# A change to a kernel

A Trainium2 kernel in Tile. Each change is traced through the code before it is run; then its result is given, and at the end why.

## The inputs

From the reference program:

~~~python
D_MODEL = 2048
BATCH = 1
SEQ = 512
DEPTH = 1
DEC_BATCH = 8
DEC_SEQ = 1
PAST_LEN = 2048
PAGE_SIZE = 128
N_META = 16
HEAD_DIM = 64
N_Q_HEADS = 16
N_KV_HEADS = 4
Q_PER_KV = N_Q_HEADS // N_KV_HEADS
ATTN_WIDTH = N_Q_HEADS * HEAD_DIM
KV_WIDTH = N_KV_HEADS * HEAD_DIM
WINDOW = 128
BLOCK = 128
ROPE_THETA = 10000.0
SSM_WIDTH = D_MODEL // 2
SSM_GROUP = 16
N_SSM_GROUPS = SSM_WIDTH // SSM_GROUP
SSM_STATE = 64
EPS = 1e-6
Q_END = ATTN_WIDTH
K_END = Q_END + KV_WIDTH
V_END = K_END + KV_WIDTH
ZA_END = V_END + ATTN_WIDTH
U_END = ZA_END + SSM_WIDTH
ZS_END = U_END + SSM_WIDTH
GA_END = ZS_END + D_MODEL
IN_WIDTH = GA_END + D_MODEL
IN_SPLITS = (Q_END, K_END, V_END, ZA_END, U_END, ZS_END, GA_END)
kernel_name = "hybrid_swa_sink_s5_meta_decode_step"
~~~

The reference program's inputs, by name, type and shape:

~~~text
x_prompt: float32 [1, 512, 2048]
x_sample: float32 [8, 1, 2048]
cache_win_k: float32 [1, 8, 128, 4, 64]
cache_win_v: float32 [1, 8, 128, 4, 64]
cache_meta_k: float32 [1, 8, 16, 4, 64]
cache_meta_v: float32 [1, 8, 16, 4, 64]
state_ssm_re: float32 [1, 8, 64, 64]
state_ssm_im: float32 [1, 8, 64, 64]
meta_tokens: float32 [16, 2048]
norm_gain: float32 [1, 2048]
w_in: float32 [1, 2048, 8704]
q_norm_gain: float32 [1, 64]
k_norm_gain: float32 [1, 64]
sinks: float32 [1, 16]
a_re: float32 [1, 64, 64]
a_im: float32 [1, 64, 64]
log_dt: float32 [1, 64]
b_re: float32 [1, 64, 64, 16]
b_im: float32 [1, 64, 64, 16]
c_re: float32 [1, 64, 16, 64]
c_im: float32 [1, 64, 16, 64]
d_skip: float32 [1, 1024]
w_glu: float32 [1, 1024, 1024]
b_glu: float32 [1, 1024]
w_attn_out: float32 [1, 1024, 2048]
w_ssm_out: float32 [1, 1024, 2048]
w_out: float32 [1, 2048, 2048]
~~~

## The kernel

This version passes the check below. Parts that the changes do not touch are left out, as marked.

~~~python
import math
from contextlib import ExitStack
import numpy as np
import concourse.bass as bass
import concourse.tile as tile
from concourse import mybir
F32 = mybir.dt.float32
F32R = mybir.dt.float32r
I32 = mybir.dt.int32
AF = mybir.ActivationFunctionType
ALU = mybir.AluOpType
AX = mybir.AxisListType
P = 128
L = 66
NB = 2
NC = 132
CH = 268
# ... lines 18 to 69 left out
        self.free, self.spots, self.at = [[f, 0] for f in flats], dict(spots), {}
# ... lines 71 to 76 left out
    def tile(self, shape, dt, name=None):
        n = int(np.prod(shape[1:]))
        if name not in self.at:
            spot = self.spots.get(name)
            if spot:
                base, o = spot
                if base not in self.at:
                    self.at[base] = self.take(self.spots[base, "size"])
                self.at[name] = self.at[base][:, o:]
            else:
                self.at[name] = self.take(n)
        t = self.at[name][:, 0:n]
        return shaped(t if dt == F32 else t.bitcast(dt), shape[1:])
def spots():
    r, o = {("early", "size"): 704, ("prod", "size"): 512, ("late", "size"): 192, ("pow", "size"): 192}, 0
    for nm, n in (("ex_c", 32), ("ex_k", 32), ("ex_r", 32), ("ex_q", 32), ("ex_i", 32), ("sc_n", 64), ("sc_k", 64), ("sc_r", 64),
                  ("sc_s", 64), ("sc_q", 64), ("f_g", 64), ("f_n", 32), ("st32", 32), ("st64", 64), ("m2", 32)):
# ... lines 94 to 96 left out
    for nm, o in (("c96_1", 0), ("c96_2", 192), ("ct1", 0), ("ct2", 256), ("fts", 0)):
        r[nm] = ("prod", o)
    for nm, o in (("Z", 0), ("zc", 64), ("zc2", 128)):
# ... lines 100 to 105 left out
    for nm, sh in KEPT:
# ... lines 107 to 111 left out
def ssm_prep(nc, K, tmp, psum, dram, R, ident, a_prm, later):
# ... lines 113 to 122 left out
    for _ in range(7):
# ... lines 124 to 199 left out
    def powers(tab, z, cnt, tag):
        v.memset(tab[:, 0, :, 0], 1.0)
        v.memset(tab[:, 1, :, 0], 0.0)
        zs = [z]
# ... lines 204 to 224 left out
    zs = yield from powers(T6, z, 6, "za")
# ... lines 226 to 236 left out
    for _ in range(8):
# ... lines 238 to 240 left out
    with later():
# ... lines 242 to 247 left out
    FD = dram.tile([8, 32, P], F32, name="FD")
# ... lines 249 to 269 left out
def ssm_consts(nc, pool, dram, R, D, ub, a_bT, a_bN, a_cT, e32, d_skip, later, free):
# ... lines 271 to 303 left out
    while not free():
# ... lines 305 to 328 left out
    with later():
# ... lines 330 to 338 left out
    kD = dram.tile([P, P], F32, name="kD4", bufs=2)
# ... lines 340 to 376 left out
def ssm_block(nc, pool, R, D, ub, y_out, later):
    v = nc.vector
    U, T = R["U"][ub % 2], R["T"][ub % 2]
    w = pool.tile([P, NB, 4, 2, L], F32, name="w", bufs=1)
    H = R["H"]
# ... lines 382 to 390 left out
    with later():
# ... lines 392 to 443 left out
    with later():
# ... lines 445 to 474 left out
def rsqrt_dve(nc, pool, out, v_, shape, tag, end="t", iters=3):
# ... lines 476 to 478 left out
    v.tensor_scalar(out=oi, in0=vi, scalar1=1, scalar2=None, op0=ALU.arith_shift_right)
    v.tensor_scalar(out=oi, in0=oi, scalar1=-1.0, scalar2=1597463007.0, op0=ALU.mult, op1=ALU.add)
    for _ in range(iters):
        v.tensor_tensor(out=t, in0=v_, in1=out, op=ALU.mult)
        v.scalar_tensor_tensor(out=t, in0=t, scalar=-0.5, in1=out, op0=ALU.mult, op1=ALU.mult)
# ... lines 484 to 491 stand in the diff
        nc.gpsimd.dma_start(out=x[:, :, cols], in_=src)
        for bl in (slice(0, 2), slice(4, 12)):
            nc.gpsimd.dma_start(out=sw[:, bl, cols], in_=swap[:, bl])
        for e in range(2):
            half = slice(64 * e, 64 * e + 64)
            for dst, r, w in ((rb[half, 4:12, cols], rq, 260), (rb[half, 0:2, cols], rk, CH)):
                s = r[e::2, c * w + w - 4:c * w + w]
                nc.gpsimd.dma_start(out=dst, in_=s.unsqueeze(0).to_broadcast([64] + list(s.shape)))
        yield 0.0
    for _ in range(6):
        yield None
    for dst, bl, n in ((qs, slice(4, 12), 0), (kvs[:, 0:2], slice(0, 2), 2)):
        v.tensor_scalar(out=dst, in0=x[:, bl], scalar1=smc[:, n:n + 1], scalar2=smc[:, 4:5], op0=ALU.mult, op1=ALU.mult)
        v.tensor_scalar(out=sw[:, bl], in0=sw[:, bl], scalar1=smc[:, n + 1:n + 2], scalar2=smc[:, 5:6], op0=ALU.mult,
                        op1=ALU.mult)
        v.tensor_tensor(out=dst, in0=dst, in1=sw[:, bl], op=ALU.add)
        v.tensor_tensor(out=dst, in0=dst, in1=rb[:, bl], op=ALU.mult)
    v.tensor_copy(out=kvs[:, 2:4], in_=x[:, 2:4])
    yield 2.0
    yield None
    with later():
        nc.tensor.transpose(out=ps[0:64, 0:128], in_=qs.rearrange("p b s -> p (b s)"), identity=idn)
# ... lines 514 to 521 stand in the diff
    kD = dram.tile([2, 8, 2, P], F32, name="kD")
    for b in range(8):
        nc.gpsimd.dma_start(out=qD[:, b], in_=qt[8 * b:8 * b + 8])
    for i in range(2):
        for b in range(2):
            nc.gpsimd.dma_start(out=kD[i, :, b], in_=kt[16 * i + 8 * b:16 * i + 8 * b + 8])
# ... lines 528 to 534 stand in the diff
    for r in range(4):
        nc.gpsimd.dma_start(out=vn[r::4], in_=kD[1].rearrange("s b (e d) -> (s b e) d", e=2))
    NK, CK = 144, 9
# ... lines 538 to 565 stand in the diff
    v.scalar_tensor_tensor(out=m[:, 0:1], in0=m[:, 0:1], scalar=0.125, in1=sk, op0=ALU.mult, op1=ALU.max)
    v.tensor_scalar(out=m[:, 1:2], in0=m[:, 0:1], scalar1=-1.0, scalar2=None, op0=ALU.mult)
    yield 0.5
    nc.scalar.activation(out=s, in_=s, func=AF.Exp, bias=m[:, 1:2], scale=0.125, accum_out=m[:, 2:3])
    nc.scalar.activation(out=m[:, 3:4], in_=sk, func=AF.Exp, bias=m[:, 1:2])
    yield None
# ... lines 572 to 578 stand in the diff
    oD = dram.tile([P, 64], F32, name="oD")
    nc.gpsimd.dma_start(out=oD, in_=o)
    yield 0.5
    return oD
class Attn:
    def __init__(self, nc, pool, psum, dram, C, oT, gates, raw, rk, rq, later):
        self.nc, self.pool, self.psum, self.dram, self.C, self.oT = nc, pool, psum, dram, C, oT
# ... lines 586 to 595 left out
        self.held, self.later = None, later
    def load(self, i, W, row):
        nc, pool = self.nc, self.pool
        cs = slice(CH - W, CH)
        t = pool.tile([P, 2, 2, W], F32, name="sbw")
        for k in range(2):
            nc.sync.dma_start(out=t[:, k], in_=self.raw[i][k][:, :, cs])
        sb, sw = t[:, 0], t[:, 1]
        rb = pool.tile([P, 2 * W], F32, name="rb")
        for e in range(2):
            nc.sync.dma_start(out=rb[64 * e:64 * e + 64], in_=row(e).unsqueeze(0).to_broadcast([64, 2 * W]))
        return sb, sw, rb
    def load_q(self, kv):
        self.pre = [self.load(4 + n, 260, lambda h: self.rq[2 * n + h]) for n in (2 * kv, 2 * kv + 1)]
    def rope(self, parts, W, g, gs, blocks=False):
        v, C = self.nc.vector, self.C
        sb, sw, rb = parts
        cs = slice(CH - W, CH)
        v.scalar_tensor_tensor(out=sb, in0=sb, scalar=g, in1=C["cos"][:, :, cs], op0=ALU.mult, op1=ALU.mult)
        v.scalar_tensor_tensor(out=sw, in0=sw, scalar=gs, in1=C["sin"][:, :, cs], op0=ALU.mult, op1=ALU.mult)
        yield 1.2
        v.tensor_tensor(out=sb, in0=sb, in1=sw, op=ALU.add)
        rb = rb.rearrange("p (c w) -> p c w", c=2)
        if blocks:
            o = sw.rearrange("p c w -> p (c w)")[:, 0:512]
            for c in range(2):
                x, y = (t[:, c, 0:256].rearrange("p (s b i) -> p b s i", s=2, b=4) for t in (sb, rb))
                v.tensor_tensor(out=o.rearrange("p (b c s i) -> p c b s i", b=4, c=2, s=2)[:, c], in0=x, in1=y, op=ALU.mult)
            sb = o
        else:
            v.tensor_tensor(out=sb, in0=sb, in1=rb, op=ALU.mult)
        yield 1.3
        return sb
    def keys(self, k_out):
        nc, v = self.nc, self.nc.vector
        rows = [self.load(e, CH, lambda h: self.rk[2 * e + h]) for e in range(2)]
        yield None
        for e in range(2):
            sb = yield from self.rope(rows[e], CH, self.C["kg"], self.C["kgs"])
            nc.sync.dma_start(out=k_out[e], in_=sb)
            for h in range(2):
                kv, own = 2 * e + h, slice(64 * h, 64 * h + 64)
# ... lines 638 to 642 left out
                T = [sb[own, c, 8:264].rearrange("p (s b i) -> p b s i", s=2, b=4) for c in range(2)]
                KH, KL = self.KH[kv], self.KL[kv]
# ... lines 645 to 652 left out
    def values(self, e):
        nc, pool = self.nc, self.pool
        sb = pool.tile([P, 2, CH], F32, name="sv")
# ... lines 656 to 665 left out
        with self.later():
            ps, pm = (self.psum.tile([P, 512], F32, name=n) for n in ("tr", "wg"))
            for b in range(4):
                nc.tensor.transpose(out=ps[:, 128 * b:128 * b + 128], in_=vb[:, b], identity=self.C["idn"])
            nc.tensor.transpose(out=pm[0:64, 0:128], in_=mt.rearrange("p r c i -> p (r c i)"), identity=self.C["idn"])
# ... lines 671 to 674 left out
    def queries(self, kv):
        nc, v = self.nc, self.nc.vector
        for j in range(2):
            sb = yield from self.rope(self.pre[j], 260, self.C["qg"], self.C["qgs"], True)
            for h in range(2):
# ... lines 680 to 682 left out
                qv = q.rearrange("p b x -> p (b x)")
                nc.scalar.copy(out=qv[hi], in_=src)
                v.tensor_tensor(out=qv[lo], in0=src, in1=qv[hi].bitcast(F32), op=ALU.subtract)
                self.QT[(kv, 2 * j + h)] = q
                yield 0.7
    def scores(self, kv, b):
        nc, pool, v, C = self.nc, self.pool, self.nc.vector, self.C
        KH = self.KH[kv].rearrange("p b k -> p (b k)")
        KL = self.KL[kv].rearrange("p b k -> p (b k)")
        k0 = 144 * (b - 1) + 16 if b else 0
        S = pool.tile([P, 4, 145], F32, name="S")
        nc.gpsimd.tensor_copy(out=S[:, :, 144], in_=C["sink"][:, 4 * kv:4 * kv + 4])
        for j in range(2):
            ps = self.psum.tile([P, 2, 512], F32, name="aux")
            for e in range(2):
                q = self.QT[(kv, 2 * j + e)][:, b]
# ... lines 699 to 702 left out
            nc.scalar.copy(out=S[:, r, 0:144], in_=ps[:, :, off:off + 144])
            prev = ps[:, :, 0:128] if b else C["neg"].unsqueeze(2).to_broadcast([P, 2, P])
            v.copy_predicated(out=S[:, r, 16:144], mask=bc(C["mprev"], 1, 2), data=prev)
        return S
    def softmax(self, kv, S):
        nc, pool, v, C = self.nc, self.pool, self.nc.vector, self.C
        m = pool.tile([P, 4], F32, name="m")
        v.tensor_reduce(out=m, in_=S, axis=AX.X, op=ALU.max)
        v.tensor_scalar(out=m, in0=m, scalar1=-0.125, scalar2=None, op0=ALU.mult)
        den = pool.tile([P, 4], F32, name="den")
        for r in range(4):
            nc.scalar.activation(out=S[:, r], in_=S[:, r], func=AF.Exp, bias=m[:, r:r + 1], scale=0.125,
# ... lines 715 to 718 left out
        for r in range(4):
            nc.scalar.activation(out=Pn[:, r], in_=S[:, r, 16:144], func=AF.Copy, scale=den[:, r:r + 1])
        v.tensor_tensor(out=Pm, in0=S[:, :, 0:16], in1=bc(den, 2, 16), op=ALU.mult)
        return Pn, Pm
    def turn(self, kv, b, Pn, Pm):
        nc, pool, v, C = self.nc, self.pool, self.nc.vector, self.C
        ps, pv = (self.psum.tile([P, 512], F32, name=n) for n in ("tr", "wg"))
        for r in range(4):
            nc.tensor.transpose(out=ps[:, 128 * r:128 * r + 128], in_=Pn[:, r], identity=C["idn"])
        nc.tensor.transpose(out=pv[0:64, 256:384], in_=Pm.rearrange("p r k -> p (r k)"), identity=C["idn"])
        po = pool.tile([P, 4, P], F32, name="po", bufs=1)
        pt = ps.rearrange("p (r q) -> p r q", r=4)
        v.tensor_tensor(out=po, in0=pt, in1=bc(C["mown"], 1, 4), op=ALU.mult)
        for r in range(4):
            nc.scalar.activation(out=self.pm[0:64, r], in_=pv[0:64, 256:384], func=AF.Copy, scale=C["bd64"][:, r:r + 1])
        parts = [(self.D[kv][b], po), (self.Vm[:, 64 * kv:64 * kv + 64], self.pm)]
        if b:
            pp = pool.tile([P, 4, P], F32, name="pp", bufs=1)
            nc.scalar.copy(out=pp, in_=pt)
            parts.append((self.V[b - 1][:, 64 * kv:64 * kv + 64], pp))
        return pv, parts
    def weigh(self, kv, b, pv, parts):
# ... lines 741 to 745 left out
        for x in range(2):
            o, g = (t[:, :, 0:256].rearrange("p c (s b i) -> p b c s i", s=2, b=4)[:, b]
                    for t in (self.oT[:, 2 * kv + x], self.zr[:, x]))
            nc.vector.tensor_tensor(out=o, in0=pv[:, 128 * x:128 * x + 128].rearrange("p (c s i) -> p c s i", c=2, s=2),
                                    in1=g, op=ALU.mult)
    def gate(self, kv):
        self.zr = self.pool.tile([P, 2, 2, 260], F32, name="zr", bufs=1)
        self.nc.sync.dma_start(out=self.zr.rearrange("p x c w -> p x (c w)"),
                               in_=self.gates[2 * kv:2 * kv + 2].rearrange("x p w -> p x w"))
    def blocks(self, kv, last):
        for b in range(4):
            yield None
            if b == 1 and not last:
                self.load_q(kv + 1)
            with self.later():
                S = self.scores(kv, b)
            yield 0.8
            held, self.held = self.held, (kv, b)
            if held:
                with self.later():
                    parts = self.turn(*held, *self.P)
                yield 0.8
                yield None
# ... lines 769 to 774 stand in the diff
                self.nc.vector.tensor_tensor(out=dv, in0=self.VV[:, 1:4, ks], in1=self.VV[:, 0:3, ks], op=ALU.subtract)
                self.D[kv] = [self.VV[:, 0, ks]] + [dv[:, i] for i in range(3)]
            self.P = self.softmax(kv, S)
            yield 1.2
        if last:
            yield None
            with self.later():
                parts = self.turn(*self.held, *self.P)
            yield 0.8
            yield None
            with self.later():
# ... lines 786 to 795 stand in the diff
        yield None
        yield None
        ps = self.psum.tile([P, 2, 512], F32, name="aux")
        with self.later():
            nc.tensor.transpose(out=ps[:, 0, 0:128], in_=o.rearrange("p a d -> p (a d)"), identity=self.C["idn"])
        for e in range(2):
            part = slice(64 * e, 64 * e + 64)
            src = ps[part, 0, 0:128].rearrange("p (c j b e) -> p e b c j", c=2, j=4, e=2)[:, e]
            for c in range(2):
                v.scalar_tensor_tensor(out=self.oT[part, :, c, 256:260], in0=src[:, :, c], scalar=4.0, in1=zs[part, :, c],
# ... lines 806 to 812 stand in the diff
BUDGET2, BUDGET3, BUDGET4 = 5.8, 3.2, 4.8
HIGH = 4000
NDELAY = 2
ATTC = (("kg", 1), ("kgs", 1), ("qg", 1), ("qgs", 1), ("mown", P), ("mprev", P), ("bd64", 4), ("sink", 16))
# ... lines 817 to 824 stand in the diff
class Background:
    def __init__(self, tc, lanes=3):
        self.tc, self.after = tc, ()
        self.lanes = [[] for _ in range(lanes)]
        self.credit, self.fair, self.cap = 0.0, True, 3.0
    def add(self, gen, lane=0):
        self.lanes[lane].append(gen)
    def step(self, budget):
        self.credit = min(self.credit, self.cap) + budget
        ways = list(self.lanes)
        while any(ways) and self.credit > 0:
            for q in ways if self.fair else ways[:1]:
                if not q or self.credit <= 0:
                    continue
                try:
                    with ExitStack() as st:
                        for ins in self.after:
                            st.enter_context(self.tc.issue_after(ins))
# ... lines 843 to 851 left out
    def drain(self):
        while any(self.lanes):
            self.step(1e6)
        self.credit = 0.0
class Stream:
# ... lines 857 to 874 left out
    def fill(self, n):
        while self.made < min(self.limit, self.i + n):
# ... lines 877 to 882 left out
class Quads:
# ... lines 884 to 886 left out
    def __init__(self, tc, nc, w, first, n, pool, more_raw, more_parts):
        self.tc, self.nc, self.w, self.first, self.n, self.pool = tc, nc, w, first, n, pool
        self.more, self.fourth, self.mr, self.mp = None, None, more_raw, more_parts
        self.loaded, self.made, self.i = 0, 0, 0
        self.raw, self.parts = {}, {}
    def load(self, upto):
        while self.loaded < min(upto, 4 * self.n):
            k = self.loaded
            pool, bufs = (self.pool, 3) if k % (3 + self.mr) < 3 else (self.more, self.mr)
            if k == 3 and self.fourth:
                pool, bufs = self.fourth, 1
            if pool is None:
                return
            t = pool.tile([P, 8, P], F32, name="raw", bufs=bufs)
            with self.tc.high_priority(offset=HIGH):
                self.nc.sync.dma_start(out=t, in_=self.w[self.first + k])
            self.raw[k] = t
            self.loaded += 1
    def make(self, r):
        nc = self.nc
        q, s = divmod(r, 7)
        if self.LOADS[s] is not None:
            self.load(4 * q + self.LOADS[s] + 4)
# ... lines 910 to 912 left out
        pool, bufs = (self.pool, 3) if r % (3 + self.mp) < 3 else (self.more, self.mp)
# ... lines 914 to 925 left out
    def upto(self, n):
        while self.made < min(7 * self.n, n):
# ... lines 928 to 933 left out
def trunk(tc, A, O):
    nc = tc.nc
    v = nc.vector
    PS, DR = bass.MemoryType.PSUM, bass.MemoryType.DRAM
    st = ExitStack()
    ent = st.enter_context
    cst = ent(tc.tile_pool(name="cst", bufs=1))
    wp = ent(tc.tile_pool(name="wp", bufs=2))
    ev = ent(tc.tile_pool(name="ev", bufs=2))
    dram = ent(tc.tile_pool(name="dram", bufs=1, space=DR))
    auxc, mmc = (tc.tile_pool(name=n, bufs=b, space=PS) for n, b in (("auxp", 1), ("mmp", 2)))
    aux, mmp = auxc.__enter__(), mmc.__enter__()
    bg = Background(tc)
    bud, grain = [BUDGET], [4]
    ws = Stream(tc, nc, wp, A["w"])
    def const(name, pool=cst, dt=F32, bufs=None):
        t = pool.tile(list(A[name].shape), dt, name="k_" + name, bufs=bufs)
        nc.sync.dma_start(out=t, in_=A[name])
        return t
    R_ = cst.tile([P, 2, CH], F32, name="R")
    at = att = oT = orp = None
    gD = dram.tile([48, P, 520], F32, name="gD")
    yD = dram.tile([8, P, 520], F32, name="yD")
# ... lines 957 to 959 left out
    xn = tc.tile_pool(name="xn", bufs=1)
    xp = xn.__enter__()
# ... lines 962 to 967 left out
    def xk(t, kt, c, w0):
        if (kt % 2, c) == (0, 1):
            return quarter[id(t)][:, kt // 2, w0:CH]
        return t[:, kt // 2, (0, 1 + c)[kt % 2], w0:CH]
    def xkeep(kt, src, c):
        g = gain[:, kt:kt + 1]
        if c is None and kt % 2:
            dst = [(t[:, kt // 2, 1:3] for t in (xh, xl))]
            src = [src]
        else:
            cs = range(2) if c is None else (c,)
            dst = [[xk(t, kt, c, 0) for t in (xh, xl)] for c in cs]
            src = [src[:, c] for c in cs] if len(cs) > 1 else [src]
        dst = [list(d) for d in dst]
# ... lines 982 to 987 left out
    def mm(n, hi_of, lo_of, w0, budget=None, after=None, pool=None, name=None):
        ps = pool.tile([P, 2, 512], F32, name=name) if pool else mmp.tile([P, 2, 512], F32, name="mm")
        W = CH - w0
        for h in range(n):
            wh, wl = ws.get()
            for k in range(8):
                kt = 8 * h + k
                first, last = kt == 0, kt == 8 * n - 1
                for (wt, xo, f, l) in ((wh, hi_of, first, False), (wh, lo_of, False, False), (wl, hi_of, False, last)):
                    for c in range(2):
                        m = nc.tensor.matmul(ps[:, c, 0:W], lhsT=wt[:, k], rhs=xo(kt, c), start=f, stop=l)
                if k % grain[0] == grain[0] - 1:
                    bg.last = m.ins
                    bg.after = (ws.dve,) if at is not None else ()
                    bg.step((bud[0] if budget is None else budget) * grain[0] / 8)
# ... lines 1003 to 1011 left out
    nx = 0
    def xblock(**kw):
        nonlocal nx
        i, nx = XORDER[nx], nx + 1
# ... lines 1016 to 1028 left out
    with tc.tile_pool(name="xld", bufs=2, side="right") as xld:
# ... lines 1030 to 1032 left out
        for _ in range(NWARM):
            nc.tensor.matmul(wt[:, 0:P], lhsT=ones, rhs=ones, start=True, stop=True)
        acc = xld.tile([P, 2, CH], F32, name="acc", bufs=1)
        def square(kt):
            sq = acc if kt == 0 else xld.tile([P, 2, CH], F32, name="xsq")
            nc.scalar.activation(out=sq, in_=xrs[kt], func=AF.Square)
            if kt:
                v.tensor_tensor(out=acc, in0=acc, in1=sq, op=ALU.add)
        def keep(i, ps):
# ... lines 1042 to 1044 left out
            early.append((i, t[:, :, 0:260]))
        xrs, early = [], []
        NB0 = 3
        ps3 = [aux.tile([P, 2, 512], F32, name="aux")] + [mmp.tile([P, 2, 512], F32, name="mm") for _ in range(2)]
        gain = cst.tile([P, 16], F32, name="gain")
        pieces = {0: 1, 1: 1, 2: 2, 4: 4, 8: 4, 12: 4}
        for kt in range(16):
            xr = xld.tile([P, 2, CH], F32, name="xr", bufs=NXR)
            xrs.append(xr)
            nc.sync.dma_start(out=xr, in_=A["x"][:, kt])
            if kt == 0:
                nc.sync.dma_start(out=gain, in_=A["gain"])
            if kt % 8 == 0:
                first = ws.made
                w3 = [ws.tiles(first + j) if kt == 0 else ws.tiles(first + j, xld) for j in range(NB0)]
                ws.made = ws.i = first + NB0
            kp = xkeep(kt, xr, None)
            next(kp)
            for j in range(NB0):
                if kt in pieces:
                    ws.piece(first + j, w3[j], slice(kt % 8, kt % 8 + pieces[kt]))
            next(kp)
            for (_, wh, wl), ps in zip(w3, ps3):
                for (wt, xo, f, l) in ((wh, xh, kt == 0, False), (wh, xl, False, False), (wl, xh, False, kt == 15)):
                    for c in range(2):
                        nc.tensor.matmul(ps[:, c, 0:260], lhsT=wt[:, kt % 8], rhs=xk(xo, kt, c, 8), start=f, stop=l)
            if kt > 1:
                square(kt - 2)
# ... lines 1073 to 1077 left out
        idn = const("idn")
# ... lines 1079 to 1091 left out
        for i, t0, n in toks:
            dg = xld.tile([P, P], F32, name="dg")
            v.tensor_scalar(out=dg[0:n, 0:n], in0=idn[0:n, 0:n], scalar1=rt[0:n, i:i + 1], scalar2=None, op0=ALU.mult)
# ... lines 1095 to 1099 left out
        for i, t in early:
            evac(XORDER[i], t)
        nx = NB0 + 2
    C = {"idn": idn}
    e32, dsk, bglu, smc = const("e32"), const("dsk"), const("bglu"), const("smc")
    sp, Ds = None, {}
    ready, done, uDs = -1, 0, {}
    def ssm_sets():
        nonlocal ready
        for ub in range(8):
            Ds[ub] = {}
            yield from ssm_consts(nc, sp, dram, S, Ds[ub], ub, A["bT"], A["bN"], A["cT"], e32, dsk,
                                  lambda: tc.issue_after(bg.last), lambda: ub - 2 not in Ds)
            ready = ub
    def load_u():
        for ub in sorted(uDs):
            if ub < done + 2:
                ssm_load(nc, S["U"][ub % 2], uDs.pop(ub))
    def ssm(ub):
        nonlocal done
        while ready < ub:
            yield None
        yield from ssm_block(nc, sp, S, Ds[ub], ub, yD[ub], lambda: tc.issue_after(bg.last))
# ... lines 1123 to 1125 left out
    rawD = dram.tile([12, 2, P, 2, CH], F32, name="rawD")
    skD, rkD = (dram.tile([4, 2 * CH], F32, name=n) for n in ("skD", "rkD"))
    sqD, rqD = (dram.tile([16, 520], F32, name=n) for n in ("sqD", "rqD"))
    C["sel"] = const("sel")
    sqs = []
    def heads(i):
        W = CH if i < 4 else 260
# ... lines 1133 to 1136 left out
        nc.sync.dma_start(out=rawD[i][0][:, :, CH - W:], in_=sb)
# ... lines 1138 to 1140 left out
        for q in range(4):
            b = 32 * (q ^ 1)
            nc.sync.dma_start(out=rawD[i][1][b:b + 32, :, CH - W:], in_=sb[32 * q:32 * q + 32])
        sq = ev.tile([P, 2, W], F32, name="t")
        nc.scalar.activation(out=sq, in_=sb, func=AF.Square)
        sqs.append(sq)
        if i % 2:
            if "ax" not in S:
                S["ax"] = aux.tile([P, 2, 512], F32, name="aux")
            ps = S["ax"][:, 1, P:]
            for c in range(2):
                for j in range(2):
                    o = 64 * j + 32 * c
                    nc.tensor.matmul(ps[o:o + 32, 0:W], lhsT=C["sel"], rhs=sqs[j][:, c], start=True, stop=True)
# ... lines 1155 to 1161 left out
    def head_norms():
        for src, dst, p, n in ((skD, rkD, 67, 32), (sqD, rqD, P, 65)):
            r1 = ev.tile([p, n], F32, name="z")
            r2 = ev.tile([p, n], F32, name="z")
            flat2 = lambda t: t.rearrange("a b -> (a b)").rearrange("(p n) -> p n", n=n)
            nc.sync.dma_start(out=r1, in_=flat2(src))
            v.tensor_scalar(out=r1, in0=r1, scalar1=1.0 / 64, scalar2=1e-6, op0=ALU.mult, op1=ALU.add)
            rsqrt_dve(nc, ev, r2, r1, [p, n], "t", "")
# ... lines 1170 to 1179 stand in the diff
                m = nc.tensor.matmul(bank, lhsT=wt[:, p], rhs=x(p, e), start=first and f and p == 0,
                                     stop=l and p == 7, skip_group_check=not first and len(ps) == 8)
        bg.last = m.ins
    def quad(qs, x, banks, y, done, late=False, step=lambda: None, last=None):
        a, b, c, d = banks
# ... lines 1185 to 1189 left out
        W = [qs.get() for n in range(4)] if late else []
# ... lines 1191 to 1197 left out
        for n, (bank, k) in enumerate(first):
            if late and n < 3:
                continue
            product(bank, qs.get(), x[k], n < 3)
# ... lines 1202 to 1206 left out
        product(c, qs.get(), x[2], False)
# ... lines 1208 to 1211 left out
        if not late:
            product(a, qs.get(), x[1], True)
# ... lines 1214 to 1217 left out
        if last:
            last[0]()
        product(b, qs.get(), x[5], False)
        with tc.high_priority(offset=HIGH):
            if last:
                last[1](b)
# ... lines 1224 to 1227 left out
    tauc = tc.tile_pool(name="tau", bufs=1, side="right")
    tau = tauc.__enter__()
    tbc = tc.tile_pool(name="tb", bufs=1, side="right")
    tb = tbc.__enter__()
    tt = [tau.tile([P, 2, 4, 260], F32R, name=f"tau{p}") for p in range(8)]
    def taus():
        xgs = []
        def load(p):
            if p < 8:
                xgs.append(tb.tile([P, 2, 2, CH], F32, name="xg", bufs=4))
                with tc.issue_after(bg.last):
                    nc.sync.dma_start(out=xgs[p], in_=A["x"][:, 2 * p:2 * p + 2])
        for p in range(3):
            load(p)
        yield 0.0
        for p in range(8):
            load(p + 3)
# ... lines 1245 to 1247 left out
            T = tb.tile([P, 4, 260], F32, name="T", bufs=2)
# ... lines 1249 to 1256 left out
    bg.add(taus())
    qs = Quads(tc, nc, A["w"], ws.i + 2 * NA, NQ, wp, 3, 2)
    ws.limit = qs.first
    for i in range(NA):
        if i == NA - 1:
            bg.drain()
            tbc.__exit__(None, None, None)
            qrc = tc.tile_pool(name="qr", bufs=1, side="right")
            qs.more = qrc.__enter__()
            qs.load(3)
            xblock(after=lambda h: qs.upto(1 + h))
        else:
            xblock()
    mmc.__exit__(None, None, None)
    prc = tc.tile_pool(name="prf", bufs=1, space=PS)
    prp = prc.__enter__()
# ... lines 1273 to 1275 left out
    S = {}
    flats = [xp.tile([P, 8 * CH], F32, name="work", tag=n) for n in ("xhq", "xlq")]
    bg.add(ssm_prep(nc, kept(flats[0][:, 0:NKEPT]), Places([flats[1], flats[0][:, NKEPT:]], spots()), aux, dram, S, C["idn"],
                    A["prm"], lambda: tc.issue_after(bg.last)))
    kD = dram.tile([P, NKEPT], F32, name="kept")
    def again():
        nc.gpsimd.dma_start(out=kD, in_=flats[0][:, 0:NKEPT])
        quarters()
        raw = [qs.more.tile([P, 8, P], F32, name="raw", bufs=3).rearrange("p k n -> p (k n)") for _ in range(3)]
        raw = [raw[n // 3][:, CH * (n % 3):CH * (n % 3) + CH] for n in range(8)]
        for n, r in enumerate(raw):
            nc.sync.dma_start(out=r, in_=A["x"][:, 2 * n, 1])
        yield 0.0
        yield None
        for n, r in enumerate(raw):
            list(xkeep(2 * n, r, 1))
            yield 0.5
    for q in range(NQ):
        if q == NQ - 1:
            bg.drain()
# ... lines 1296 to 1299 left out
        i0, nx, nst = nx, nx + 2, 0
        def step():
            nonlocal nst
            nst += 1
            if (q, nst) == (NQ - 1, 3):
                bg.add(again())
            bg.step(GBUDGET if q < NQ - 1 else 1.2)
            if q == NQ - 1:
                if nst == 1:
                    ws.i = ws.made = qs.first + 4 * NQ
                    ws.limit = NUNIT
                if nst > 4:
                    ws.fill(nst - 4)
        quad(qs, xs, [banks[k] for k in "abcd"], y, lambda n: evac(XORDER[i0 + n], y[n], y[n]), step=step)
    prc.__exit__(None, None, None)
    mmc = tc.tile_pool(name="mmp", bufs=2, space=PS)
    mmp = mmc.__enter__()
# ... lines 1317 to 1322 stand in the diff
    nc.sync.dma_start(out=kt_, in_=kD)
    S.update(kept(kt_))
    for n_, (kind, n) in enumerate(ORDER1):
        kw = {} if n_ else dict(pool=aux, name="aux")
        if kind == "x":
            xblock(**kw)
            continue
        if kind == "h":
            heads(n)
            if n == 11:
                head_norms()
                bg.add(samples(), lane=2)
            continue
        if sp is None:
            spool = tc.tile_pool(name="ssm", bufs=2, side="right")
            sp = spool.__enter__()
            S["T"] = [sp.tile([P, 4, P], F32, name="T") for _ in range(2)]
            S["U"] = [sp.tile([P, 4, 16 + NC], F32, name="U") for _ in range(2)]
            for T, U in zip(S["T"], S["U"]):
# ... lines 1342 to 1344 left out
            S["H"] = sp.tile([P, 4, 2, 9 + NC], F32, name="H", bufs=1)
            S["d0"] = [sp.tile([P, 8, L], F32, name="d0") for _ in range(2)]
            for t in (S["H"][:, :, :, 8], *(d[:, :, 0] for d in S["d0"])):
                nc.gpsimd.memset(t, 0.0)
            S["ax"] = S.get("ax") or aux.tile([P, 2, 512], F32, name="aux")
            S["bu"] = [aux.tile([P, 512], F32, name=n) for n in ("tr", "wg")] + [S["ax"][:, 0]]
            S["kp"] = S["ax"][:, 1, 0:P]
            bg.add(ssm_states(nc, sc, sp, S, A["h0"]), lane=1)
            bg.add(ssm_sets(), lane=1)
            grain[0] = GRAIN
        ps = mm_x(0, **kw)
        uf = sp.tile([P, 2, CH], F32, name="uf", bufs=1)
        with tc.high_priority(offset=HIGH):
            v.tensor_tensor(out=uf, in0=ps, in1=R_, op=ALU.mult)
        uD = dram.tile([P, 2 * CH], F32, name="uD", bufs=8)
        nc.gpsimd.dma_start(out=uD, in_=flat(uf))
        uDs[n] = uD
        load_u()
# ... lines 1363 to 1369 stand in the diff
        spool.__exit__(None, None, None)
        scst.__exit__(None, None, None)
        orp = ent(tc.tile_pool(name="orp", bufs=1, side="right"))
        oT = orp.tile([P, 8, 2, 260], F32, name="oT")
        att = tc.tile_pool(name="att", bufs=2, side="right")
        ap = att.__enter__()
        attc = const("attc", ap, bufs=1)
        C["cos"], C["sin"] = (attc[:, CH * 2 * n:CH * 2 * n + 2 * CH].rearrange("p (c w) -> p c w", c=2) for n in range(2))
        o = 4 * CH
        for nm, n in ATTC:
            C[nm] = attc[:, o:o + n]
            o += n
        C["mprev"] = C["mprev"].bitcast(I32)
        C["bd64"] = C["bd64"][0:64]
        nc.scalar.activation(out=C["sink"], in_=C["sink"], func=AF.Copy, scale=8.0)
        C["neg"] = ap.tile([P, 1], F32, name="neg", bufs=1)
        nc.gpsimd.memset(C["neg"], NEG)
        at = Attn(nc, ap, aux, dram, C, oT, gD[24:32], rawD, rkD, rqD, lambda: tc.issue_after(bg.last))
        vals = [at.values(e) for e in range(2)]
        keys = at.keys(O["k"])
        for g in (*vals, keys):
            next(g)
        yield None
# ... lines 1393 to 1398 stand in the diff
        for kv in range(4):
            yield from at.queries(kv)
            if kv == 0:
# ... lines 1402 to 1407 stand in the diff
    bud[0] = BUDGET2
    bg.add(attention())
    def part(ts):
        return lambda k, c: ts[k][:, 260 * c:260 * c + 260]
    def pieces(t, n):
# ... lines 1413 to 1418 left out
    def attended():
        nonlocal late
        for i, (cache, out) in enumerate((("wk", "s_win_k"), ("wv", "s_win_v"))):
            nc.gpsimd.dma_start(out=O[out][:, 0:127], in_=A[cache])
            nc.gpsimd.dma_start(out=O[out][:, 127], in_=smp[1][i].rearrange("s b d -> s (b d)"))
        att.__exit__(None, None, None)
        late = tc.tile_pool(name="late", bufs=1, side="right")
        a2 = late.__enter__().tile([P, 16, 520], F32R, name="A2")
# ... lines 1427 to 1432 left out
    while nx < 47:
# ... lines 1434 to 1436 left out
    for kt in range(16):
        for c in range(2):
            nc.tensor.matmul(ps[:, c, 0:260], lhsT=w2[kt // 8][0][:, kt % 8], rhs=xk(xl, kt, c, 8), start=kt == 0, stop=False)
# ... lines 1440 to 1444 left out
    for kt in range(16):
        for j in range(2):
            for c in range(2):
                nc.tensor.matmul(ps[:, c, 0:260], lhsT=w2[kt // 8][j][:, kt % 8], rhs=xk(xh, kt, c, 8), start=False,
                                 stop=(kt, j) == (15, 1))
    with tc.high_priority(offset=HIGH):
        evac(XORDER[47], ps[:, :, 0:260])
# ... lines 1452 to 1467 left out
    sD = dram.tile([16, P, 520], F32, name="sD")
    for i in range(16):
        gs = ev.tile([P, 2, 260], F32, name="t")
        nc.sync.dma_start(out=flat(gs), in_=gD[i])
        ps = mm(1, part(Y2), part(Y2[8:]), 8)
        with tc.high_priority(offset=HIGH):
            z = ev.tile([P, 2, 260], F32, name="z")
# ... lines 1475 to 1480 stand in the diff
    cb = []
    qs = Quads(tc, nc, A["w"], NUNIT, 8, wp, 4, 2)
    qs.fourth = ent(tc.tile_pool(name="fourth", bufs=1))
    for i in range(16):
        p = i // 2
# ... lines 1486 to 1491 left out
        if i > 12:
            qs.load(i - 11)
        if i == 15:
            qs.upto(1)
        ps = mm(1, part(Ah), part(Al), 8)
        with tc.high_priority(offset=HIGH):
# ... lines 1498 to 1502 left out
            cb.append(c)
# ... lines 1504 to 1511 left out
    late.__exit__(None, None, None)
    qs.more = ent(tc.tile_pool(name="rwp", bufs=1, side="right"))
    mmc.__exit__(None, None, None)
    prc = tc.tile_pool(name="prp", bufs=1, space=PS)
    prp = prc.__enter__()
    for j in range(0, 16, 2):
        xr, y = [], []
        for n in range(2):
            xr.append(ev.tile([P, 2, 260], F32, name="t"))
            nc.sync.dma_start(out=xr[n], in_=A["x"][:, j + n, :, 8:CH])
            y.append(ev.tile([P, 2, 260], F32, name="z"))
# ... lines 1523 to 1534 left out
        quad(qs, [lambda p, e, n=n: cb[p][:, e, n] for n in range(7)], [banks[k] for k in "abcd"], y, done, late=j == 0,
             last=(ready, finish))
    for t in (prc, auxc):
        t.__exit__(None, None, None)
# ... lines 1539 to 1546 left out
def _constants():
# ... lines 1548 to 1562 left out
    h["idn"] = np.eye(P, dtype=np.float32)
    return h
def _layout(i):
# ... lines 1566 to 1578 left out
    za, u, zs = (units(w, a, a + 1024) for a in (1536, 2560, 3584))
# ... lines 1580 to 1585 left out
    xw = xw.reshape(2048, 48, P)[:, XORDER]
    x = list(np.concatenate([gs, zs, za, ga]).reshape(48, 2, P, 1024)[XORDER])
    n0 = 5 + NA
    parts = [np.stack([x.pop(0) for _ in range(3)], 1).reshape(6, P, 1024)] + [x.pop(0) for _ in range(n0 - 3)]
    parts.append(quads(xw[:, n0:n0 + 2 * NQ].reshape(2048, 256 * NQ)))
    del x[:2 * NQ]
    heads = np.concatenate([k, va, q])
    for kind, n in ORDER1:
        parts.append(x.pop(0) if kind == "x" else (u if kind == "u" else heads)[2 * n:2 * n + 2])
# ... lines 1595 to 1599 left out
    for nm in "qk":
        gq = i[nm + "_norm_gain"][0]
        sw = np.concatenate([gq[32:], gq[:32]])
        h[nm + "g"] = cc(np.concatenate([gq, gq])[:, None])
        h[nm + "gs"] = cc(np.concatenate([sw, sw])[:, None])
    h["smc"] = cc(np.concatenate([h[nm] for nm in ("qg", "qgs", "kg", "kgs")] + [h[nm][:, 0, 264:265] for nm in ("cos", "sin")], 1))
    h["sink"] = np.broadcast_to(i["sinks"][0][None], (P, 16))
    h["bd64"] = np.concatenate([h["bd64"]] * 2)
    h["attc"] = cc(np.concatenate([h.pop(nm).reshape(P, 2 * CH) for nm in ("cos", "sin")] + [h.pop(nm) for nm, _ in ATTC], 1))
    h["ssk"] = cc(np.tile(i["sinks"][0], 8)[:, None])
    for nm in "kv":
        a = np.concatenate([i[f"cache_meta_{nm}"][0], i[f"cache_win_{nm}"][0][:, 1:]], 1)
        a = np.repeat(a.transpose(0, 2, 1, 3), 4, axis=1).reshape(P, 143, 64)
        h[nm + "c"] = cc(a if nm == "k" else a.transpose(0, 2, 1))
        h["w" + nm] = cc(i[f"cache_win_{nm}"][0][:, 1:].reshape(8, 127, 256))
# ... lines 1615 to 1635 left out
def _results(r):
# ... lines 1637 to 1641 left out
    kv = []
    for nm in "kv":
        a = np.zeros((536, 256), np.float32)
        a[cols] = r[nm].reshape(256, 2 * CH).T
        kv.append(a.reshape(536, 4, 64))
    win = [a[400:528][None, None] for a in kv]
    meta = [a[0:16][None, None] for a in kv]
# ... lines 1649 to 1651 left out
    sw = [r[k].reshape(1, 8, 128, 4, 64) for k in ("s_win_k", "s_win_v")]
    out = (y[16:528][None], y[528:][:, None], win[0], win[1], meta[0], meta[1], ps[0], ps[1], sw[0], sw[1], ss[0], ss[1])
    return tuple(np.ascontiguousarray(a) for a in out)
def kernel(**inputs):
    import concourse.bacc as bacc
    from concourse.bass_utils import run_bass_kernel_spmd
    arrays = _layout(inputs)
    nc = bacc.Bacc("TRN2", target_bir_lowering=False, num_devices=1)
    A, O = {}, {}
    for k, a in arrays.items():
        A[k] = nc.dram_tensor("in_" + k, a.shape, mybir.dt.from_np(a.dtype), kind="ExternalInput").ap()
    for k, s in _OUTS.items():
        O[k] = nc.dram_tensor("out_" + k, s, F32, kind="ExternalOutput").ap()
    with tile.TileContext(nc, schedule_with_timeline_sim=True) as tc:
        trunk(tc, A, O)
    r = run_bass_kernel_spmd(nc, [{"in_" + k: a for k, a in arrays.items()}], core_ids=[0])
    return _results({k: r.results[0]["out_" + k] for k in _OUTS})
~~~

## The check

Each version is built for the chip and then run in the instruction-level simulator with its race detector on. The run must end, and the outputs must be finite and agree with the reference within bounds. A version can fail by a data race, a semaphore race, a deadlock, NaN or inf, wrong values, a read of memory that it has not written, or a refusal by the build. The simulator fills memory that was never written with NaN and refuses most reads of bytes that still belong to an earlier tile. Tile gives a tile its slot at its first write; tiles of one tag take their slots in the order in which the code first writes them, while other ready work may be reordered; a deadlock over slots is found when the kernel is built.

## Change 1, to the kernel above

~~~diff
--- before.py
+++ after.py
@@ -484,8 +484,9 @@
         v.scalar_tensor_tensor(out=out, in0=t, scalar=1.5, in1=out, op0=ALU.add, op1=ALU.mult)
 def sample_heads(nc, pool, dram, smc, idn, raw, rk, rq, ps, later):
     v = nc.vector
-    x, sw, rb = (pool.tile([P, 12, 8], F32, name=n, bufs=1) for n in ("x12", "s12", "r12"))
-    qs, kvs = (pool.tile([P, n, 8], F32, name=nm, bufs=1) for nm, n in (("qs", 8), ("kvs", 4)))
+    all_ = pool.tile([P, 576], F32, name="x12", tag="cache")
+    x, sw, rb, qs, kvs = (all_[:, a:a + 8 * n].rearrange("p (n s) -> p n s", s=8)
+                          for a, n in ((0, 12), (96, 12), (192, 12), (288, 8), (352, 4)))
     for c in range(2):
         cols = slice(4 * c, 4 * c + 4)
         src, swap = (raw[:, k, :, c, 264:268].rearrange("n p j -> p n j") for k in range(2))
@@ -514,8 +515,7 @@
         nc.tensor.transpose(out=ps[0:32, 128:256], in_=kvs.rearrange("p b s -> p (b s)"), identity=idn)
     yield 0.0
     yield None
-    qt = pool.tile([64, P], F32, name="qt", bufs=1)
-    kt = pool.tile([32, P], F32, name="kt", bufs=1)
+    qt, kt = all_[0:64, 384:512], all_[0:32, 0:128]
     nc.scalar.copy(out=qt, in_=ps[0:64, 0:128])
     nc.scalar.copy(out=kt, in_=ps[0:32, 128:256])
     qD = dram.tile([8, 8, P], F32, name="qD")
@@ -528,7 +528,7 @@
     return qD, kD
 def sample_weigh(nc, pool, dram, qD, kD, a_sink, a_kc, a_vc, later):
     v = nc.vector
-    qv, vn = (pool.tile([P, 64], F32, name=n, tag=t, bufs=1) for n, t in (("qv", "x12"), ("vn", "s12")))
+    qv, vn = (pool.tile([P, 64], F32, name=n, bufs=1) for n in ("qv", "vn"))
     sk = pool.tile([P, 1], F32, name="sk", bufs=1)
     nc.gpsimd.dma_start(out=qv, in_=qD.rearrange("s b (e d) -> (s b e) d", e=2))
     nc.gpsimd.dma_start(out=sk, in_=a_sink)
@@ -538,28 +538,29 @@
     s = pool.tile([P, NK], F32, name="ssc", bufs=1)
     new = kD[0].rearrange("s b (e d) -> (s b e) d", e=2)
     def load_k(c):
-        t = pool.tile([P, CK, 64], F32, name="cache", bufs=1)
+        t = pool.tile([P, CK, 64], F32, name="cache")
         n = CK if c < 15 else CK - 1
-        with later():
-            nc.sync.dma_start(out=t[:, 0:n], in_=a_kc[:, c * CK:c * CK + n])
-            if n < CK:
-                for r in range(4):
-                    nc.sync.dma_start(out=t[r::4, n], in_=new)
+        nc.gpsimd.dma_start(out=t[:, 0:n], in_=a_kc[:, c * CK:c * CK + n])
+        if n < CK:
+            for r in range(4):
+                nc.gpsimd.dma_start(out=t[r::4, n], in_=new)
         return t
     def load_v(c):
-        t = pool.tile([P, 4, NK - 1], F32, name="cache", bufs=1)
-        with later():
-            nc.sync.dma_start(out=t, in_=a_vc[:, 4 * c:4 * c + 4])
+        t = pool.tile([P, 4, NK - 1], F32, name="cache")
+        nc.gpsimd.dma_start(out=t, in_=a_vc[:, 4 * c:4 * c + 4])
         return t
     def weighed(load, by, n, out):
+        more = load(0)
+        yield 0.0
+        yield None
+        yield None
         for c in range(16):
-            t = load(c)
-            yield 0.0
-            for _ in range(CWAIT):
-                yield None
+            t, more = more, load(c + 1) if c < 15 else None
             v.tensor_tensor(out=t, in0=t, in1=by, op=ALU.mult)
             v.tensor_reduce(out=out[:, c * n:(c + 1) * n], in_=t, axis=AX.X, op=ALU.add)
             yield 1.5
+            for _ in range(CWAIT):
+                yield None
     yield from weighed(load_k, bc(qv, 1, CK), CK, s)
     m = pool.tile([P, 4], F32, name="m", bufs=1)
     v.tensor_reduce(out=m[:, 0:1], in_=s, axis=AX.X, op=ALU.max)
@@ -572,7 +573,7 @@
     v.tensor_tensor(out=m[:, 2:3], in0=m[:, 2:3], in1=m[:, 3:4], op=ALU.add)
     v.reciprocal(out=m[:, 2:3], in_=m[:, 2:3])
     v.tensor_scalar(out=s, in0=s, scalar1=m[:, 2:3], scalar2=None, op0=ALU.mult)
-    o = pool.tile([P, 64], F32, name="o_s", tag="r12", bufs=1)
+    o = pool.tile([P, 64], F32, name="o_s", tag="qv", bufs=1)
     yield 0.5
     yield from weighed(load_v, bc(s[:, 0:NK - 1], 1, 4), 4, o)
     v.scalar_tensor_tensor(out=o, in0=vn, scalar=s[:, NK - 1:NK], in1=o, op0=ALU.mult, op1=ALU.add)
@@ -769,6 +770,8 @@
                 with self.later():
                     self.weigh(*held, *parts)
             if b == 0:
+                while not self.gated(kv):
+                    yield None
                 self.gate(kv)
                 ks = slice(64 * kv, 64 * kv + 64)
                 dv = self.pool.tile([P, 3, 64], F32, name="dV", bufs=1)
@@ -786,10 +789,10 @@
                 self.weigh(*self.held, *parts)
     def sample(self, oD):
         nc, pool, v = self.nc, self.pool, self.nc.vector
-        o = pool.tile([P, 2, 64], F32, name="o_s", bufs=1)
+        o = pool.tile([P, 2, 64], F32, name="o_s", tag="sv")
         for n in range(2):
             nc.gpsimd.dma_start(out=o[:, n], in_=oD)
-        zs = pool.tile([P, 8, 2, 4], F32, name="zs", bufs=1)
+        zs = pool.tile([P, 8, 2, 4], F32, name="zs", tag="dV", bufs=1)
         for c in range(2):
             nc.gpsimd.dma_start(out=zs[:, :, c], in_=self.gates[:, :, 260 * c + 256:260 * c + 260].rearrange("b p w -> p b w"))
         yield None
@@ -806,7 +809,7 @@
                                        op0=ALU.mult, op1=ALU.mult)
         yield 0.0
 NUNIT = 176
-CWAIT = 2
+CWAIT = 1
 GRAIN = 2
 BUDGET = 6.4
 GBUDGET = 0.4
@@ -817,8 +820,9 @@
 NXR = 10
 NWARM = 9
 NA, NQ = 4, 14
-XORDER = list(range(16, 25)) + list(range(16)) + list(range(32, 48)) + list(range(25, 32))
-ORDER1 = [(k, 0) for k in "xuhhhuhhhuhhhuhhhuuuu"]
+XORDER = (list(range(16, 25)) + list(range(16)) + list(range(32, 16 + 2 * NQ)) + list(range(25, 32))
+          + list(range(16 + 2 * NQ, 48)))
+ORDER1 = [(k, 0) for k in "xuhuhuhuhuhuhuhuhhhhh"]
 for _k in "hu":
     for _n, _i in enumerate([i for i, o in enumerate(ORDER1) if o[0] == _k]):
         ORDER1[_i] = (_k, _n)
@@ -1170,10 +1174,10 @@
             nc.sync.dma_start(out=flat2(dst), in_=r2)
     smp = []
     def samples():
-        qk = yield from sample_heads(nc, sp, dram, smc, C["idn"], rawD, rkD, rqD, S["ax"][:, 1, P:],
+        qk = yield from sample_heads(nc, smpl, dram, smc, C["idn"], rawD, rkD, rqD, S["ax"][:, 1, P:],
                                      lambda: tc.issue_after(bg.last))
-        smp.extend([*qk, (yield from sample_weigh(nc, sp, dram, *qk, A["ssk"], A["kc"], A["vc"],
-                                                   lambda: tc.issue_after(bg.last)))])
+        smp.extend(qk)
+        smp.append((yield from sample_weigh(nc, smpl, dram, *qk, A["ssk"], A["kc"], A["vc"], lambda: tc.issue_after(bg.last))))
     def product(bank, W, x, first, ps=range(8)):
         for p in ps:
             for (wt, e, f, l) in ((W[0], 0, True, False), (W[0], 1, False, False), (W[1], 0, False, True)):
@@ -1317,6 +1321,8 @@
     qrc.__exit__(None, None, None)
     tauc.__exit__(None, None, None)
     bg.drain()
+    smplc = tc.tile_pool(name="smpl", bufs=2)
+    smpl = smplc.__enter__()
     scst = tc.tile_pool(name="scst", bufs=1, side="right")
     sc = scst.__enter__()
     kt_ = sc.tile([P, NKEPT], F32, name="kept")
@@ -1363,7 +1369,7 @@
         bg.add(ssm(n))
     def attention():
         nonlocal at, att, oT, orp
-        while len(smp) < 3:
+        while not smp:
             yield None
         nc.sync.dma_start(out=O["pst"], in_=S["pst"])
         nc.sync.dma_start(out=O["sst"], in_=S["sst"])
@@ -1393,6 +1399,7 @@
         for g in vals:
             yield from g
         yield from keys
+        at.gated = lambda kv: max(XORDER.index(24 + 2 * kv + n) for n in range(2)) < nx
         at.load_q(0)
         grain[0] = 4
         yield None
@@ -1402,6 +1409,8 @@
                 for _ in range(NDELAY):
                     yield None
             yield from at.blocks(kv, kv == 3)
+        while len(smp) < 3:
+            yield None
         yield from at.sample(smp[2])
         yield from attended()
     bg.fair, bg.cap = False, 2.0
@@ -1475,6 +1484,7 @@
             v.scalar_tensor_tensor(out=z, in0=gs, scalar=1.0, in1=ps, op0=ALU.add, op1=ALU.mult)
             nc.sync.dma_start(out=sD[i], in_=flat(z))
     bg.drain()
+    smplc.__exit__(None, None, None)
     xn.__exit__(None, None, None)
     Ah, Al = parts["a"]
     cbp = ent(tc.tile_pool(name="cbp", bufs=1))
~~~

### Trace

1. Hunks in order.
 - `sample_heads`: `x, sw, rb, qs, kvs` become slices of one `all_` [P,576] in tag "cache"; `qt`, `kt` become slices of it.
 - `sample_weigh`: `qv`, `vn` get own tags; `o` takes tag "qv".
 - `load_k`/`load_v`: tag "cache" at the pool's count (2), DMAs move from sync to gpsimd, `later()` goes. `weighed` prefetches one load.
 - `blocks`: waits on `self.gated(kv)` before `gate`.
 - `sample`: `o` takes tag "sv", `zs` takes tag "dV".
 - `CWAIT` 2 to 1; `XORDER` and `ORDER1` reordered.
 - `samples` uses a new left pool `smpl` (bufs 2), with `smp` filled in two parts; `attention` starts on `not smp` and waits for three entries before `at.sample`.
 - `smpl` opens after a drain and closes before `xn`.

2. Slices of `all_`: x 0:96, sw 96:192, rb 192:288, qs 288:352, kvs 352:384, `qt` 384:512 on 64 partitions, `kt` 0:128 on 32 partitions. `kt` covers x and part of sw. Does it destroy live data? The last reads of x and sw are the products, the sum with `sw[:, bl]` and `v.tensor_copy(out=kvs[:, 2:4], in_=x[:, 2:4])`, traced before `nc.scalar.copy(out=kt, ...)`; Tile orders that write after those reads. The transposes read qs and kvs, which `kt` and `qt` do not touch. The (n s) split keeps each view contiguous, so `"p b s -> p (b s)"` is legal. Closed.

3. Unwritten bytes: sw blocks 2:4 and rb blocks 2:4 are never loaded, but the compute uses only `slice(4, 12)` and `slice(0, 2)`. All of qs and kvs is written before the transposes. `qt` and `kt` are fully written before their DMAs. Closed.

4. Rotation of "cache", two slots. `all_` takes slot 0. `load(0)` takes slot 1. Trip c=0: `t, more = more, load(c + 1) if c < 15 else None` parses as a pair, so t is chunk 0 and chunk 1 wants slot 0, last read by the qD/kD DMAs, traced in `sample_heads`. Trip 7: chunk 8 takes the slot of chunk 6, whose multiply and reduce were traced in trip 6. Trip 15 loads nothing. The load that waits depends only on earlier traced reads, so no cycle of slots arises. The values pass starts with chunk 0 in the slot of key chunk 14, already consumed. Sizes: 576, 9*64=576 and 4*143=572 elements fit one slot size.

5. Loads on gpsimd: SWDGE plain copies, legal by the Trainium skill's DMA page, which ties only cast and accumulate to it and transposes to HWDGE. That page warns that same-queue DMAs are not ordered: chunk 15's `t[0:n]` and `t[r::4, n]` write disjoint bytes, and `new` reads kD in DRAM, a tracked tile written earlier. Tile supplies the semaphores to the DVE readers. Without `later()` no wait is lost.

6. `o` on tag "qv", bufs 1: qv's last reader is the key pass, traced before o's first write in the value pass. vn keeps its own slot until the final `scalar_tensor_tensor`. Closed.

7. `sample`: `o` in "sv" is 128 floats against 536; two earlier sv tiles are consumed in `values`. `zs` in "dV" is 64 floats against 192; the last reads of `dv` are the `weigh` matmuls at the end of `blocks(3, True)`, traced earlier. Closed.

8. Does attention now close memory that samples still uses? `spool.__exit__` formerly waited for three entries since samples lived in `sp`. Now `sample_weigh` uses `smpl`, and `smp.extend(qk)` comes after the transposes into `S["ax"]`. A later "aux" tile therefore follows every S["ax"] access by samples. `smp[1]` is kD and `smp[2]` is oD, as before. Closed.

9. `XORDER`: 9+16+12+7+4 = 48, each number once. Indices 0..36 equal the old ones; 25..31 move from 41..47 to 37..43, and 44..47 move from 37..40 to 44..47. `_layout` builds weights through the same list, and `n0 = 9` with 28 quad units ends at 37. The single "x" in `ORDER1` is index 37; `while nx < 47` runs 38..46; `evac(XORDER[47], ...)` receives unit 47. `evac`'s body is left out.

10. `ORDER1`: x, eight "uh" pairs, hhhh: 1+16+4 = 21, with 8 u and 12 h. First u still precedes first h, so `S["ax"]` is made there. A head pair split by a u occurred before too (heads 8 and 9). `uD` has 8 buffers, and `load_u` keeps to `ub < done + 2`. Closed.

11. `gated`: `max(XORDER.index(...)) < nx`. But `i, nx = XORDER[nx], nx + 1` precedes the block's matmuls, so the flag is true while that block is still being traced. Can `gate` read gD before evac writes it? Needed: index 37 for kv 0, 39 for kv 1, 41 for kv 2, 43 for kv 3. Attention is added at nx=38. An xblock takes two weight units of `BUDGET2` = 5.8, i.e. 11.6 credit in four steps at grain 4.

12. Before attention starts, samples, added at heads(11), the last `ORDER1` entry, must pass six Nones and two more. If a None ends the lane for that step (the handler's lines are left out), that is about eight or more steps. At grain 2 or 4 this is one to two blocks. Then to gate(1): ropes of keys 5, queries 7.8, blocks(0) 10.4, queries 7.8, then 1.6: 32.6, or 2.8 blocks, ignoring Nones. Gate(1) is at index 40 at the earliest even with no samples delay, past 39. Gate(2) adds 19: 51.6, 4.4 blocks, index 42, past 41. Gate(3): 70.6, 6.1 blocks, index 44, past 43.

13. That third margin is thin by itself, yet step 12's samples delay, the unseen yields of `values` and `keys`, and seven or eight Nones per `blocks` all push it later. The early-flag weakness is real but is not met on this fixed trace. Nor can the wait hang: nx grows from the foreground, and it is 48 or nearly so by the drain.

14. `while len(smp) < 3: yield None` in lane 0: lane 2 must still run with `fair` False. `ways[:1]` is the first remaining way; attention already relied on this wait while samples ran in lane 2. Closed on that use.

15. Pools: `smpl` opens on the left after `xn`, closes just before `xn` and after `bg.drain()`, so last-in first-out holds for the printed left pools. Space: new set is 4608+256+256+4+576+16 = 5716 B against about 5460 B removed from `sp`. In the attention phase it is roughly 5 KiB extra, and with `late` 5.6 KiB. The totals cannot be formed because many tiles are left out.

16. Weighing: no fault is certain on the printed lines. The riskiest new access is `gate(3)` reading gD[30:32] under a flag set too early; the credit count in steps 12 and 13 closes it. The remaining uncertainty is space and the omitted lines. The forecast is a pass.

Verdict before the run: it passes the check (chance of passing: 73 in 100).

### Result

The version passed the check.

## Why change 1 passed

A near version produced NaN or inf:

~~~text
NonfiniteError: gD_73 has 66560 nan elements, 50%
~~~

From that version to this one (the hunks that bear on the fault; 7 others are left out):

~~~diff
--- before.py
+++ after.py
@@ -770,4 +771,6 @@
                     self.weigh(*held, *parts)
             if b == 0:
+                while not self.gated(kv):
+                    yield None
                 self.gate(kv)
                 ks = slice(64 * kv, 64 * kv + 64)
@@ -818,5 +821,6 @@
 NWARM = 9
 NA, NQ = 4, 14
-XORDER = list(range(16, 25)) + list(range(16)) + list(range(32, 48)) + list(range(25, 32))
+XORDER = (list(range(16, 25)) + list(range(16)) + list(range(32, 16 + 2 * NQ)) + list(range(25, 32))
+          + list(range(16 + 2 * NQ, 48)))
 ORDER1 = [(k, 0) for k in "xuhuhuhuhuhuhuhuhhhhh"]
 for _k in "hu":
@@ -1396,4 +1400,5 @@
             yield from g
         yield from keys
+        at.gated = lambda kv: max(XORDER.index(24 + 2 * kv + n) for n in range(2)) < nx
         at.load_q(0)
         grain[0] = 4
~~~

The easiest place to break was `gate(kv)`, which loads `gates[2 * kv:2 * kv + 2]` from `gD[24:32]`. Attention now starts on `while not smp`, before sampling ends, so gate rows may be requested before the foreground has traced their writes. Tile can only order a read after a write already traced.

The near version has the old `XORDER` with units 25 to 31 at indices 41 to 47, and no `gated`; the hunks shown do not touch the early start, so it is taken to have that too. `gate(0)` needs unit 24 (index 8) and unit 25 (index 41), while attention is added at `nx` = 38. One of two rows unwritten is 66560 of 2·128·520 = 133120 elements, the message's 50%. The message names `gD_73`, not the reader; `gate(0)` is the likely one.

Here `XORDER` puts 25 to 31 at indices 37 to 43. Index 37 is the "x" that opens `ORDER1`, so unit 25 is traced before attention is added. For later heads `while not self.gated(kv)` holds until indices 39, 41 and 43 have been started. The kernel before the change waited for `len(smp) < 3`, which delayed attention past all 32 cache chunks. The rule comes from the code and the message.

On a chip. No chip run of this version is shown, and a pass in the simulator leaves that open.

The trace in hindsight. Steps 11 to 13 decided it: gate indices 37, 39, 41, 43 against the credit count. The sums recount: 32.6, 51.6, 70.6 at 11.6 per block. 

The third margin is weaker than 6.1 blocks suggests, since carried credit (up to 2.0) is not counted; the waits in `blocks` and the samples delay supply the slack. The result settles that the early flag, `nx` rising before the block's own write, is not met in this check. The passing version still contains that weakness.

Step 12 rested on the left-out handler of a None, step 14 on the same handler, step 9 on `evac`, and step 15 on unprinted space totals, which the pass settles for the build.

To carry over. When a background generator is started earlier, list each DRAM row it reads, find the foreground index that writes that row, and check that the guard opens only after that write is traced, not when its block begins.
